# A change to a kernel

A Trainium2 kernel in raw Bass for eight cores. Each change is traced through the code before it is run; then its result is given, and at the end why.

## The reference

~~~python
import math
import jax, jax.numpy as jnp
from jax import lax
D_MODEL = 1024
BATCH = 4
SEQ = 4096
DEPTH = 1
N_META = 16
D_MIX = D_MODEL
D_CONV = D_MIX // 2
D_SSM = D_MIX - D_CONV
CONV_WIDTH = 31
SSM_GROUP = 16
N_SSM_GROUPS = D_SSM // SSM_GROUP
SSM_STATE = 64
N_DIR = 2
D_FF = 4 * D_MODEL
D_IN_PROJ = 2 * D_CONV + D_SSM
DT_MIN = 1e-3
DT_MAX = 1e-1
NORM_EPS = 1e-5
def _rms_norm(x, g):
    xf = x.astype(jnp.float32)
    y = xf * lax.rsqrt(jnp.mean(jnp.square(xf), axis=-1, keepdims=True) + NORM_EPS)
    return (y * g.astype(jnp.float32)).astype(x.dtype)
def _layer_norm(x, g, b):
    xf = x.astype(jnp.float32)
    xc = xf - jnp.mean(xf, axis=-1, keepdims=True)
    y = xc * lax.rsqrt(jnp.mean(jnp.square(xc), axis=-1, keepdims=True) + NORM_EPS)
    return (y * g.astype(jnp.float32) + b.astype(jnp.float32)).astype(x.dtype)
def _conv_module(v, gate, conv_w, conv_b, ln_g, ln_b):
    u = v * jax.nn.sigmoid(gate)
    pad = CONV_WIDTH // 2
    y = lax.conv_general_dilated(
        u, conv_w[:, None, :].astype(u.dtype), window_strides=(1,),
        padding=[(pad, pad)], dimension_numbers=('NWC', 'WIO', 'NWC'),
        feature_group_count=D_CONV)
    y = y + conv_b.astype(u.dtype)
    return jax.nn.silu(_layer_norm(y, ln_g, ln_b))
def _linear_recurrence_op(left, right):
    a_l, b_l = left
    a_r, b_r = right
    return a_r * a_l, a_r * b_l + b_r
def _s5_direction(u, lam_re, lam_im, log_dt, b_re, b_im, c_re, c_im, reverse):
    f32 = jnp.float32
    lam = lax.complex(lam_re.astype(f32), lam_im.astype(f32))
    dt = jnp.exp(log_dt.astype(f32))[:, None]
    lam_bar = jnp.exp(lam * dt)
    b_mat = lax.complex(b_re.astype(f32), b_im.astype(f32))
    b_bar = ((lam_bar - 1.0) / lam)[..., None] * b_mat
    c_mat = lax.complex(c_re.astype(f32), c_im.astype(f32))
    bu = jnp.einsum('gph,blgh->blgp', b_bar, u.astype(jnp.complex64))
    a = jnp.broadcast_to(lam_bar, bu.shape)
    _, states = lax.associative_scan(_linear_recurrence_op, (a, bu), reverse=reverse, axis=1)
    return jnp.einsum('ghp,blgp->blgh', c_mat, states).real
def _s5_mixer(u, lam_re, lam_im, log_dt, b_re, b_im, c_re, c_im, d_skip, glu_w, glu_b):
    bsz, length, _ = u.shape
    uf = u.astype(jnp.float32)
    ug = uf.reshape(bsz, length, N_SSM_GROUPS, SSM_GROUP)
    y = _s5_direction(ug, lam_re[0], lam_im[0], log_dt[0], b_re[0], b_im[0], c_re[0], c_im[0], False)
    for d in range(1, N_DIR):
        y = y + _s5_direction(ug, lam_re[d], lam_im[d], log_dt[d], b_re[d], b_im[d],
                              c_re[d], c_im[d], True)
    y = y.reshape(bsz, length, D_SSM) + d_skip.astype(jnp.float32) * uf
    y = jax.nn.gelu(y).astype(u.dtype)
    return y * jax.nn.sigmoid(y @ glu_w + glu_b)
def setup_inputs(seed: int = 0) -> dict:
    key = jax.random.key(seed)
    ks = jax.random.split(key, 24)
    f32 = jnp.float32
    def nrm(k, shape, scale):
        return jax.random.normal(k, shape, f32) * scale
    ssm_shape = (DEPTH, N_DIR, N_SSM_GROUPS, SSM_STATE)
    n_idx = jnp.arange(SSM_STATE, dtype=f32)
    return {
        'x': nrm(ks[0], (BATCH, SEQ, D_MODEL), 1.0),
        'meta_tokens': nrm(ks[1], (N_META, D_MODEL), 1.0),
        'norm_mix_g': 1.0 + nrm(ks[2], (DEPTH, D_MODEL), 0.01),
        'w_in': nrm(ks[3], (DEPTH, D_MODEL, D_IN_PROJ), D_MODEL ** -0.5),
        'conv_w': nrm(ks[4], (DEPTH, CONV_WIDTH, D_CONV), CONV_WIDTH ** -0.5),
        'conv_b': nrm(ks[5], (DEPTH, D_CONV), 0.01),
        'conv_ln_g': 1.0 + nrm(ks[6], (DEPTH, D_CONV), 0.01),
        'conv_ln_b': nrm(ks[7], (DEPTH, D_CONV), 0.01),
        'ssm_lam_re': -0.5 + nrm(ks[8], ssm_shape, 0.01),
        'ssm_lam_im': math.pi * n_idx + nrm(ks[9], ssm_shape, 0.01),
        'ssm_log_dt': jax.random.uniform(ks[10], (DEPTH, N_DIR, N_SSM_GROUPS), f32,
                                         math.log(DT_MIN), math.log(DT_MAX)),
        'ssm_b_re': nrm(ks[11], (DEPTH, N_DIR, N_SSM_GROUPS, SSM_STATE, SSM_GROUP), (2 * SSM_GROUP) ** -0.5),
        'ssm_b_im': nrm(ks[12], (DEPTH, N_DIR, N_SSM_GROUPS, SSM_STATE, SSM_GROUP), (2 * SSM_GROUP) ** -0.5),
        'ssm_c_re': nrm(ks[13], (DEPTH, N_DIR, N_SSM_GROUPS, SSM_GROUP, SSM_STATE), SSM_STATE ** -0.5),
        'ssm_c_im': nrm(ks[14], (DEPTH, N_DIR, N_SSM_GROUPS, SSM_GROUP, SSM_STATE), SSM_STATE ** -0.5),
        'ssm_d': nrm(ks[15], (DEPTH, D_SSM), 1.0),
        'ssm_glu_w': nrm(ks[16], (DEPTH, D_SSM, D_SSM), D_SSM ** -0.5),
        'ssm_glu_b': nrm(ks[17], (DEPTH, D_SSM), 0.01),
        'w_out': nrm(ks[18], (DEPTH, D_MIX, D_MODEL), D_MIX ** -0.5),
        'norm_ffn_g': 1.0 + nrm(ks[19], (DEPTH, D_MODEL), 0.01),
        'w_ff1': nrm(ks[20], (DEPTH, D_MODEL, D_FF), D_MODEL ** -0.5),
        'w_ff2': nrm(ks[21], (DEPTH, D_FF, D_MODEL), D_FF ** -0.5),
        'norm_final_g': 1.0 + nrm(ks[22], (D_MODEL,), 0.01),
    }
def reference(x, meta_tokens, norm_mix_g, w_in, conv_w, conv_b, conv_ln_g, conv_ln_b,
              ssm_lam_re, ssm_lam_im, ssm_log_dt, ssm_b_re, ssm_b_im, ssm_c_re, ssm_c_im,
              ssm_d, ssm_glu_w, ssm_glu_b, w_out, norm_ffn_g, w_ff1, w_ff2, norm_final_g):
    bsz = x.shape[0]
    meta = jnp.broadcast_to(meta_tokens[None].astype(x.dtype), (bsz, N_META, D_MODEL))
    h = jnp.concatenate([meta, x], axis=1)
    for layer in range(DEPTH):
        z = _rms_norm(h, norm_mix_g[layer])
        p = z @ w_in[layer]
        conv_v = p[..., :D_CONV]
        conv_gate = p[..., D_CONV:2 * D_CONV]
        ssm_u = p[..., 2 * D_CONV:]
        conv_out = _conv_module(conv_v, conv_gate, conv_w[layer], conv_b[layer],
                                conv_ln_g[layer], conv_ln_b[layer])
        ssm_out = _s5_mixer(ssm_u, ssm_lam_re[layer], ssm_lam_im[layer], ssm_log_dt[layer],
                            ssm_b_re[layer], ssm_b_im[layer], ssm_c_re[layer], ssm_c_im[layer],
                            ssm_d[layer], ssm_glu_w[layer], ssm_glu_b[layer])
        mixed = jnp.concatenate([conv_out, ssm_out.astype(conv_out.dtype)], axis=-1)
        h = h + mixed @ w_out[layer]
        z = _rms_norm(h, norm_ffn_g[layer])
        h = h + jnp.square(jax.nn.relu(z @ w_ff1[layer])) @ w_ff2[layer]
    h = _rms_norm(h, norm_final_g)
    return h[:, N_META:, :]
~~~

## The kernel

This version passes the check below. Parts that the changes do not touch are left out, as marked.

~~~python
import numpy as np
from contextlib import ExitStack
import concourse.bass as bass
import concourse.mybir as mybir
from concourse.bass_utils import run_bass_kernel_spmd
F32 = mybir.dt.float32
BF16 = mybir.dt.bfloat16
AF = mybir.ActivationFunctionType
ALU = mybir.AluOpType
class _Op:
    __slots__ = ("eng", "seq", "sigval", "dma", "sem", "target")
class Prog:
# ... lines 13 to 35 left out
    def place(self, key, group, off, size, p0=0, p1=128):
        self.where[key] = (group, off, off + size, p0, p1)
    def _touch(self, k):
# ... lines 39 to 42 left out
        g, a, b, p0, p1 = self.where[k]
        best = {}
        dmas = []
        for k2, (g2, a2, b2, q0, q1) in self.live.items():
            if g2 == g or a2 >= b or a >= b2 or q0 >= p1 or p0 >= q1:
                continue
            self.gone.add(k2)
# ... lines 50 to 103 left out
    def op(self, eng, fn, r=(), w=(), sig=True):
        deps = self._deps(r, w)
        o = _Op()
        o.eng = eng
        o.dma = False
        o.sem = None
        o.target = None
        for d in deps:
            self._wait_op(eng, d)
        ins = fn(self.eng[eng])
        self.eseq[eng] += 1
        o.seq = self.eseq[eng]
        if sig:
            self.ecnt[eng] += 1
            o.sigval = self.ecnt[eng]
            ins.then_inc(self.esem[eng], 1)
            self.esigs[eng].append((o.seq, o.sigval))
            if len(self.esigs[eng]) > 4096:
                del self.esigs[eng][:2048]
        else:
            o.sigval = None
        self._record(o, r, w)
        return o
# ... lines 127 to 153 left out
D = 1024
NOWN = 2048
LT = 4128
NU = 32
def _rows(dram, k0, s):
    return bass.AP(dram.tensor, (8 * k0 + s) * D, [[8 * D, 128], [1, D]])
def _build():
    nc = bass.Bass("TRN2", target_bir_lowering=False, dynamic_dma_scratch_size=4096)
    def din(name, shape):
        return nc.dram_tensor(name, list(shape), F32, kind="ExternalInput").ap()
    xl = din("xl", [LT, D])
    w_in_d = din("w_in", [D, 1536])
    w_out_d = din("w_out", [D, D])
    w_ff1_d = din("w_ff1", [D, 4096])
    w_ff2_d = din("w_ff2", [4096, D])
    glu_w_d = din("glu_w", [512, 512])
    pv_d = din("pv", [128, 20])
# ... lines 171 to 173 left out
    gfin_d = din("gfin", [D])
# ... lines 175 to 180 left out
    out_d = nc.dram_tensor("out", [NOWN, D], F32, kind="ExternalOutput").ap()
# ... lines 182 to 184 left out
    P = Prog(nc)
    rec = [None]
    def op(eng, fn, r=(), w=(), sig=True):
        if rec[0] is None:
            P.op(eng, fn, r, w, sig)
        else:
            rec[0].append((eng, fn, r, w, sig))
    def recorded(fn, *a):
        rec[0] = []
        out = fn(*a)
        got, rec[0] = rec[0], None
        return got, out
    pb = [P.ps("pb%d" % i, [128, 512], F32) for i in range(8)]
    pbk = ["pb%d" % i for i in range(8)]
    UF = 4224
    UO = UF + 16640
    CWO = UO + 16640
    WB2 = CWO + 34816
    WB1 = WB2 + 16384
    VV1 = WB1 + 16384
    VV2 = VV1 + 16384
    ZS = VV2 + 16384
    WIN = ZS + 33280
    SG = WIN + 24576
    UST = SG + 4096
# ... lines 210 to 222 left out
    def sb(name, shape, dt, off):
        t = at(name, shape, dt, off)
        P.place(name, name, off, size(shape, dt))
        return t
    ident = sm("ident", [128, 128], BF16)
    pv = sm("pv", [128, 20], F32)
# ... lines 229 to 241 left out
    pwre = sm("pwre", [128, 17, NU], F32)
    pwim = sm("pwim", [128, 17, NU], F32)
    pxre = sm("pxre", [128, 9, NU], F32)
    pximx = sm("pximx", [128, 9, NU, 2], F32)
    BBO = smp[0]
    bbar = sm("bbar", [128, NU, 2, 16], F32)
    bbf = sm("bbf", [128, NU * 32 + 16], BF16)
    CMO = smp[0]
    cmat = sm("cmat", [128, NU, 2, 16], F32)
    cx = sb("cx", [128, NU, 2, 16], F32, UST)
    assert smp[0] <= 225151, smp[0]
    lsa = sb("lsa", [128, 3, NU], F32, UF)
# ... lines 254 to 260 stand in the diff
    winu = at("winu", [128, 8, 512], BF16, WIN)
    winv = at("winv", [128, 8, 1024], BF16, WIN + 8192)
    for k in range(8):
        P.place("winu%d" % k, "win", WIN + 1024 * k, 1024)
        P.place("winv%d" % k, "win", WIN + 8192 + 2048 * k, 2048)
    wstu = at("wstu", [128, 8, 512], F32, VV1)
    for k in range(4):
        P.place("wstu%d" % k, "wstu", VV1 + 4096 * k, 4096)
    ust = [sb("ust%d" % i, [128, 512], BF16, UST + 1024 * i) for i in range(4)]
# ... lines 270 to 276 stand in the diff
        for q in range(4):
            key = "z%s%d_%d" % (kind, b, q)
            P.place(key, "z%s%d" % (kind, b), ZS + 8192 * slot_of(kind, b), 8192)
    def nr_of(n):
        return 32 if n == 0 else 128
    def load(n):
        kind, b, q = tiles[n]
        xt = XT[xbuf[n]]
        key = "xt%d" % xbuf[n]
        if kind == "sp":
            P.dma("sp", xt[0:16, :], xl[0:16, :], w=[key])
            P.dma("sp", xt[16:32, :], xl[2064:2080, :], w=[key])
        else:
            s, hf = 2 * b + q // 2, q % 2
            P.dma("sp", xt[:], _rows(xl, (260 if kind == "far" else 2) + 128 * hf, s), w=[key])
    def norm_bufs(n):
        return nr_of(n), XT[xbuf[n]], "xt%d" % xbuf[n], ZT[n % 2], "zt%d" % (n % 2), ss[n % 4], "ss%d" % (n % 4)
    def norm_sq(n):
        nr, xt, xk, z, zk, s4, sk = norm_bufs(n)
        op("act", lambda e: e.activation(z[:nr, :], xt[:nr, :], AF.Square, scale=1.0 / 32.0, accum_out=s4[:nr, 0:1]), r=[xk], w=[zk, sk])
    def norm_pow(n):
        nr, xt, xk, z, zk, s4, sk = norm_bufs(n)
        op("pool", lambda e: e.tensor_scalar(s4[:nr, 2:3], s4[:nr, 0:1], 1e-5, None, op0=ALU.add), r=[sk], w=[sk])
        op("pool", lambda e: e.tensor_tensor(s4[:nr, 1:2], s4[:nr, 2:3], mhalf[:nr, 0:1], op=ALU.pow), r=[sk, "mhalf"], w=[sk])
    def norm_z(n):
        nr, xt, xk, z, zk, s4, sk = norm_bufs(n)
        op("act", lambda e: e.activation(z[:nr, :], xt[:nr, :], AF.Identity, scale=s4[:nr, 1:2]), r=[xk, sk], w=[zk])
    def zdst(n):
        kind, b, q = tiles[n]
        if kind == "sp":
            return zsp[:], "zsp"
        return zsl[:, slot_of(kind, b), :, q * 128:(q + 1) * 128], "z%s%d_%d" % (kind, b, q)
# ... lines 309 to 311 left out
        bi = 4
# ... lines 313 to 322 left out
    def zkeys(kind, b):
        return ["zsp"] if kind == "sp" else ["z%s%d_%d" % (kind, b, q) for q in range(4)]
# ... lines 325 to 330 left out
    def tick():
        now[0] += 1
        for fn in due.pop(now[0], []):
            fn()
    def bounce_write(name, src, skey, b, c):
        P.dma("sp", bass.AP(scr[name], 512 * b + c * 128 * 2048, [[2048, 128], [1, 512]]), src, r=[skey], w=["scr_%s%d_%d" % (name, b, c)])
    def bounce_read(name, dst, group, b):
        for s in (2 * b, 2 * b + 1):
            P.dma("sp", dst[16 * s:16 * s + 16, :, :], bass.AP(scr[name], 256 * s, [[2048, 16], [16 * 2048, 32], [1, 256]]),
                  r=["scr_%s%d_%d" % (name, b, c) for c in range(4)], w=["%s_%d" % (group, s)])
# ... lines 341 to 352 left out
    uf = at("uf", [128, 32, 256], BF16, UF)
    uo = at("uo", [128, 32, 260], BF16, UO)
    for s in range(8):
        P.place("uf_%d" % s, "uf", UF, 16384, 16 * s, 16 * s + 16)
        P.place("uo_%d" % s, "uo", UO, 16640, 16 * s, 16 * s + 16)
    for h2 in range(2):
        P.place("uo_x%d" % h2, "uo", UO, 16640)
    ufk = ["uf_%d" % s for s in range(8)]
    uok = ["uo_%d" % s for s in range(8)] + ["uo_x0", "uo_x1"]
    ucnt = [0]
    def u_chunk(kind, b, c, ev):
# ... lines 364 to 367 left out
        bi = 0 if kind == "sp" else i
        for k in range(8):
            op("pe", lambda e, k=k: e.matmul(pb[bi][:, o0:o0 + n], winu[:, k, c * 128:(c + 1) * 128], zrhs(kind, b, k),
                                             start=(k == 0), stop=(k == 7)),
               r=["winu%d" % k] + zkeys(kind, b), w=[pbk[bi]], sig=(k == 7))
# ... lines 373 to 379 left out
        name = "uf" if kind == "far" else "uo"
# ... lines 381 to 386 left out
        if c == 3:
            after(2, lambda: bounce_read(name, uf if kind == "far" else uo[:, :, 2:258], name, b))
    tmpn = [0]
    def lt():
        tmpn[0] += 1
        return sb("lt%d" % tmpn[0], [128, NU], F32, UF + 384 + 128 * tmpn[0])[:], "lt%d" % tmpn[0]
    def tt(eng, o, a, b_, o_, r, w):
        op(eng, lambda e: e.tensor_tensor(o, a, b_, op=o_), r=r, w=w)
    def small(o, a, b_, o_):
        tt("dve", o[0], a[0], b_[0], o_, [a[1], b_[1]], [o[1]])
    def lam_setup():
        lre, lim, ldt = [(lsa[:, q, :], "lsa") for q in range(3)]
        dt, are, th, rr, s, c, t1, t2, t3, a, sre, sim_ = [lt() for _ in range(12)]
        l1 = ((pwre[:, 1, :], "pwre"), (pwim[:, 1, :], "pwim"))
# ... lines 401 to 406 left out
        act(s, th, AF.Sin, scale=1.0 / 32.0)
        act(c, th, AF.Sin, scale=1.0 / 32.0, bias=hpi[:, 0:1])
        for _ in range(5):
            small(t1, c, c, ALU.mult)
# ... lines 411 to 413 left out
            small(c, t1, t2, ALU.subtract)
        op("dve", lambda e: e.memset(pwre[:, 0, :], 1.0), w=["pwre"])
        op("dve", lambda e: e.memset(pwim[:, 0, :], 0.0), w=["pwim"])
        small(l1[0], rr, c, ALU.mult)
        small(l1[1], rr, s, ALU.mult)
        op("dve", lambda e: e.tensor_scalar(a[0], l1[0][0], -1.0, None, op0=ALU.add), r=["pwre"], w=[a[1]])
        small(t1, a, lre, ALU.mult)
        small(t2, l1[1], lim, ALU.mult)
        small(sre, t1, t2, ALU.add)
        small(t1, l1[1], lre, ALU.mult)
        small(t2, a, lim, ALU.mult)
        small(sim_, t1, t2, ALU.subtract)
        small(t1, lre, lre, ALU.mult)
        small(t2, lim, lim, ALU.mult)
        small(t3, t1, t2, ALU.add)
# ... lines 429 to 438 left out
        tt("pool", bbar[:, :, 0, :], bt1[:, :, 0, :], bt2[:, :, 0, :], ALU.subtract, ["bt1", "bt2"], ["bbar"])
        tt("pool", bbar[:, :, 1, :], bt1[:, :, 1, :], bt2[:, :, 1, :], ALU.add, ["bt1", "bt2"], ["bbar"])
        op("pool", lambda e: e.memset(bbf[:, NU * 32:], 0.0), w=["bbf"])
        op("pool", lambda e: e.tensor_copy(bbf[:, 0:NU * 32], bbar[:].rearrange("p u r h -> p (u r h)")), r=["bbar"], w=["bbf"])
        op("pool", lambda e: e.tensor_scalar(cmat[:, :, 1, :], cmat[:, :, 1, :], -1.0, None, op0=ALU.mult), r=["cmat"], w=["cmat"])
        n = 1
        while n < 16:
            cmul("dve", pwre, pwim, 1, n, n)
            n *= 2
    pt1 = sb("pt1", [128, 8, NU], F32, UF + 2048)
    pt2 = sb("pt2", [128, 8, NU], F32, UF + 3072)
    def cmul(eng, re, im, k0, n, kf, dst=None):
# ... lines 451 to 455 left out
        tt(eng, x1, a_re, f_re, ALU.mult, ["pwre"], ["pt1"])
        tt(eng, x2, a_im, f_im, ALU.mult, ["pwim"], ["pt2"])
        tt(eng, re[:, d0:d0 + n, :], x1, x2, ALU.subtract, ["pt1", "pt2"], ["pwre"])
        tt(eng, x1, a_re, f_im, ALU.mult, ["pwre", "pwim"], ["pt1"])
        tt(eng, x2, a_im, f_re, ALU.mult, ["pwre", "pwim"], ["pt2"])
        tt(eng, im[:, d0:d0 + n, :], x1, x2, ALU.add, ["pt1", "pt2"], ["pwim"])
    ptx = [sb("ptx%d" % i, [128, 8, NU], F32, UO + 12288 + 1024 * i) for i in range(2)]
    pq_re = sb("pq_re", [128, 9, NU], F32, UO + 8192)
    pq_im = sb("pq_im", [128, 9, NU], F32, UO + 9344)
    def px_setup():
        eng = "dve"
        def cm(d, n, a, f, last=False):
# ... lines 468 to 477 left out
            tt(eng, pq_im[:, d:d + n, :], yr, yi, ALU.add, ["ptx0", "ptx1"], ["pq_im"])
        op(eng, lambda e: e.tensor_copy(pq_re[:, 0, :], pwre[:, 16, :]), r=["pwre"], w=["pq_re"])
        op(eng, lambda e: e.tensor_copy(pq_im[:, 0, :], pwim[:, 16, :]), r=["pwim"], w=["pq_im"])
# ... lines 481 to 485 left out
        op(eng, lambda e: e.tensor_copy(pxre[:], pq_re[:]), r=["pq_re"], w=["pxre"])
        op(eng, lambda e: e.tensor_scalar(pximx[:, :, :, 0], pq_im[:], -1.0, None, op0=ALU.mult), r=["pq_im"], w=["pximx"])
        op(eng, lambda e: e.tensor_copy(pximx[:, :, :, 1], pq_im[:]), r=["pq_im"], w=["pximx"])
    wb = [at("wb%d" % d, [128, 2, 2, 16, 128], BF16, (WB2, WB1)[d]) for d in range(2)]
    for d in range(2):
        for m in range(2):
            for q in range(4):
                P.place("wb%d_%d_%d" % (d, m, q), "wb%d" % d, (WB2, WB1)[d], 16384)
    wt2 = [[sb("wt%d%d" % (k, r), [128, 8, 4, 16], F32, (UO, UF + 8704)[k] + 2048 * r) for r in range(2)] for k in range(2)]
    wsr = [[sb("wsr%d%d" % (k, i), [128, 4, 2, 8, 16], BF16, (UO, UF + 8704)[k] + 4096 + 2048 * (i if k == 0 else 0)) for i in range(2 - k)]
           for k in range(2)]
    wcnt = [0]
    pwb = [None]
    def wb_batch(d, m, q, st_):
        i = wcnt[0] % 2
# ... lines 501 to 528 stand in the diff
        for pp in range(4):
            for ri in range(2):
                j = pp * 2 + ri
                op("pe", lambda e, pp=pp, ri=ri, j=j: e.transpose(pbv[:, j * 128:(j + 1) * 128], ws[:, pp, ri].rearrange("p s h -> p (s h)"), ident[:]),
                   r=[wk, "ident"], w=[pbk[bi]], sig=(j == 7))
        src = pbv.rearrange("p (a r x) -> p a r x", a=4, r=2)
        dst = wb[d][:, m, :, 4 * q:4 * q + 4, :].rearrange("p r a x -> p a r x")
        op("act", lambda e: e.copy(dst, src), r=[pbk[bi]], w=["wb%d_%d_%d" % (d, m, q)])
# ... lines 537 to 544 stand in the diff
        shape = [128, 4, 17, 16]
        pre = pwre[:, ks, us].rearrange("p k u -> p u k").unsqueeze(3).to_broadcast(shape)
        pim = pwim[:, ks, us].rearrange("p k u -> p u k").unsqueeze(3).to_broadcast(shape)
        cc = [cmat[:, us, r, :].unsqueeze(2).to_broadcast(shape) for r in (ri, 1 - ri)]
        t1, t2 = ct[st_]
        k1, k2 = "cta%d" % st_, "ctb%d" % st_
        tt(eng, t1[:], pre, cc[0], ALU.mult, ["pwre", "cmat"], [k1])
        tt(eng, t2[:], pim, cc[1], ALU.mult, ["pwim", "cmat"], [k2])
        tt(eng, cw[:, us, ri], t1[:], t2[:], (ALU.add, ALU.subtract)[ri], [k1, k2], ["cw%d" % i])
    vf = at("vf", [128, 16, 2, 128], F32, VV1)
    vo = at("vo", [128, NU, 2, 128], F32, VV1)
    for i in range(8):
        P.place("vf%d" % i, "vf", VV1 + 2048 * i, 2048)
    for i in range(16):
        P.place("vo%d" % i, "vo", VV1 + 2048 * i, 2048)
    wbk = [["wb%d_%d_%d" % (d, m, q) for m in range(2) for q in range(4)] for d in range(2)]
    def v_pair(kind, i, bi, ev="act"):
        for x in range(2):
            d = 1 if kind == "far" else x
            pp = 2 * i + x if kind == "far" else i
            for ri in range(2):
                o0 = (x * 2 + ri) * 128
                for m in range(2):
                    for gi in range(2):
                        g = 2 * pp + gi
                        if kind == "far":
                            rhs = uf[:, g, m:m + 255:2]
                        elif d == 0:
                            rhs = uo[:, g, m:m + 255:2]
                        else:
                            rhs = uo[:, g, 4 + m:4 + m + 255:2]
                        first = x == 0 and ri == 0 and m == 0
                        last = x == 1 and ri == 1 and m == 1
# ... lines 578 to 584 stand in the diff
            dst = vf[:, 2 * i:2 * i + 2].rearrange("p u r (j b) -> p (u r) j b", j=8)
            op("act", lambda e: e.copy(dst, src.rearrange("p x (b j) -> p x j b", j=8)), r=[pbk[bi]], w=["vf%d" % i])
            return
        for x in range(2):
            dst = vo[:, 2 * i + x].rearrange("p r (j b) -> p r j b", j=8)
            s2 = src[:, 2 * x:2 * x + 2]
            s2 = (s2 if x == 0 else s2[:, :, ::-1]).rearrange("p x (b j) -> p x j b", j=8)
            if x == 0 or i % 4 == 3:
                op("act", lambda e, dst=dst, s2=s2: e.copy(dst, s2), r=[pbk[bi]], w=["vo%d" % i])
            else:
                op("dve", lambda e, dst=dst, s2=s2: e.tensor_copy(dst, s2), r=[pbk[bi]] + ["vo%d" % i], w=["vo%d" % i])
# ... lines 596 to 610 stand in the diff
        f_im = pi.unsqueeze(3).to_broadcast([128, nu, 2, nb])
        tt(eng, x1, src, f_re, ALU.mult, rk + [kr], [tk[0]])
        tt(eng, x2, swp, f_im, ALU.mult, rk + [ki], [tk[1]])
        tt(eng, dst[0], dst[1], x1, ALU.add, [tk[0]] + dst[2], dst[3])
        tt(eng, dst[0], dst[0], x2, ALU.add, [tk[1]] + dst[3], dst[3])
    def far_reduce(u0, nu, x1t, x2t, tk, eng="dve"):
        fk = ["vf%d" % i for i in range(u0 // 2, (u0 + nu) // 2)]
        V4 = vf[:, u0:u0 + nu].rearrange("p u r (j b) -> p u r b j", j=8)
        def step(src, swp, dst, jpow, nb):
            x1 = x1t[:, 0:nu * 2 * nb].rearrange("p (u r b) -> p u r b", u=nu, r=2)
            x2 = x2t[:, 0:nu * 2 * nb].rearrange("p (u r b) -> p u r b", u=nu, r=2)
            hstep(eng, x1, x2, (dst, dst, fk, fk), src, swp, jpow, nu, nb, fk, fk, tk, tab_far)
        out = []
        for j in range(6, -1, -1):
            out.append(lambda j=j: step(V4[:, :, :, :, j + 1], V4[:, :, ::-1, :, j + 1], V4[:, :, :, :, j], 0, 16))
        for bb in range(2, -1, -1):
            out.append(lambda bb=bb: step(V4[:, :, :, bb + 1::4, 0], V4[:, :, ::-1, bb + 1::4, 0], V4[:, :, :, bb::4, 0], 7, 4))
# ... lines 628 to 633 left out
    def ops_of(fn):
        return recorded(fn)[0]
# ... lines 636 to 640 left out
    class Scan:
        def __init__(self, eng, u0, u1, tmp, ck):
            self.eng, self.u0, self.u1, self.ck = eng, u0, u1, ck
            self.x1, self.x2, self.k1, self.k2 = tmp
# ... lines 645 to 647 left out
        def tab(self, j):
            if self.eng == "dve":
                return pxr_ps[:, j, self.u0:self.u1], pxi_ps[:, j, self.u0:self.u1], "pb5", "pb4"
            return pxre[:, j, self.u0:self.u1], pximx[:, j, self.u0:self.u1], "pxre", "pximx"
        def local(self):
            nu, vk = self.nu, self.vk
            x1, x2 = [t[:, 0:nu * 32].rearrange("p (u r b) -> p u r b", u=nu, r=2) for t in (self.x1, self.x2)]
            for j in range(1, 8):
                dst, src = self.X[:, :, :, j, :], self.X[:, :, :, j - 1, :]
                hstep(self.eng, x1, x2, (dst, dst, vk, vk), src, src[:, :, ::-1, :], 0, nu, 16, vk, vk, (self.k1, self.k2), self.tab)
        def carry(self):
# ... lines 659 to 663 left out
            for b in range(15):
                src, dst, xb = C[:, :, :, b], C[:, :, :, b + 1], self.X[:, :, :, 7, b]
                tt(eng, x1, src, pr.unsqueeze(2).to_broadcast([128, nu, 2]), ALU.mult, [ck, "cx", kr], [self.k1])
                tt(eng, x2, src[:, :, ::-1], pi, ALU.mult, [ck, "cx", ki], [self.k2])
                tt(eng, dst, xb, x1, ALU.add, self.vk + [self.k1], [ck])
                tt(eng, dst, dst, x2, ALU.add, [ck, self.k2], [ck])
        def corr(self, sk, u0, u1):
# ... lines 671 to 676 left out
            for j in range(8):
# ... lines 678 to 681 left out
                tt(eng, x1, C, f_re, ALU.mult, [ck, "cx", kr], [self.k1])
                tt(eng, x2, C[:, :, ::-1, :], f_im, ALU.mult, [ck, "cx", ki], [self.k2])
                tt(eng, dst, dst, x1, ALU.add, [self.k1] + vk, vk)
                tt(eng, S[:, 0::2, :, j, :], dst[:, 0::2], x2[:, 0::2], ALU.add, [self.k2] + vk, [sk])
                tt(eng, S[:, 1::2, :, 7 - j, ::-1], dst[:, 1::2], x2[:, 1::2], ALU.add, [self.k2] + vk, [sk])
    uc = at("uc", [128, 32, 260], BF16, UF)
    for s in range(8):
        P.place("uc_%d" % s, "uc", UF, 16640, 16 * s, 16 * s + 16)
    for h2 in range(2):
        P.place("uc_x%d" % h2, "uc", UF, 16640)
    uck = ["uc_%d" % s for s in range(8)] + ["uc_x0", "uc_x1"]
    usc = [sb("usc%d" % i, [128, 512], BF16, SG + 2048 + 1024 * i) for i in range(2)]
    sgt = sb("sgt", [128, 512], F32, SG)
    def vg_chunk(kind, b, c, banks, between=None):
        n = 32 if kind == "sp" else 512
        for half in range(2):
            bi = banks[half]
            for k in range(8):
                op("pe", lambda e, k=k, bi=bi, half=half: e.matmul(
                    pb[bi][:, 0:n], winv[:, k, (1 - half) * 512 + c * 128:(1 - half) * 512 + (c + 1) * 128], zrhs(kind, b, k),
                    start=(k == 0), stop=(k == 7)),
                   r=["winv%d" % k] + zkeys(kind, b), w=[pbk[bi]], sig=(k == 7))
        gb, vb = banks
        op("act", lambda e: e.activation(sgt[:, 0:n], pb[gb][:, 0:n], AF.Sigmoid), r=[pbk[gb]], w=["sgt"])
        if between is not None:
            between()
        if kind == "sp":
            src = pb[vb][:, 0:32].rearrange("p (k s) -> p k s", k=4)
            sg_ = sgt[:, 0:32].rearrange("p (k s) -> p k s", k=4)
            dst = stsp[:, :, c, :].rearrange("p s k -> p k s")
            op("dve", lambda e: e.tensor_tensor(dst, src, sg_, op=ALU.mult), r=[pbk[vb], "sgt"], w=["stsp"])
            return
        op("dve", lambda e: e.tensor_tensor(usc[c % 2][:], pb[vb][:], sgt[:], op=ALU.mult), r=[pbk[vb], "sgt"], w=["usc%d" % (c % 2)])
        after(1, lambda: bounce_write("uc", usc[c % 2][:], "usc%d" % (c % 2), b, c))
# ... lines 716 to 741 left out
    def strip_copy(i, bi):
# ... lines 743 to 746 left out
        tt("dve", dmsk[:, i, :], pb[bi][:, 240:256], dmsk[:, i, :], ALU.add, [pbk[bi], "dmsk", "rs%d" % i], ["dmsk"])
        tt("dve", dst[:, 240:256], pb[bi][:, 256:272], dmsk[:, i, :], ALU.add, [pbk[bi], "dmsk"], ["rs%d" % i])
    def strips_out():
        for j in range(4):
            for gi in range(2):
                P.dma("sp", bass.AP(srs, (2 * j + gi) * 16 * 496, [[496, 16], [8 * 16 * 496, 4], [1, 496]]),
                      rs[32 * j:32 * j + 16, gi::2, :], r=["rs%d" % i for i in range(gi, 8, 2)], w=["srs%d_%d" % (j, gi)])
    def kf_in():
        for s in range(8):
            P.dma("sp", kf[16 * s:16 * s + 16, :, :], bass.AP(srs, (7 - s) * 16, [[496, 16], [16 * 496, 32], [1, 384]]),
                  r=["srs%d_%d" % (j, gi) for j in range(4) for gi in range(2)], w=["kf_%d" % s])
    cwx = sb("cwx", [128, 32, 40], BF16, WB2 + 10240)
    cdb = [sb("cd%d" % i, [128, 4, 40, 16], BF16, WB2 + 5120 * i) for i in range(2)]
# ... lines 760 to 766 left out
    yv = at("yv", [128, 32, 256], F32, ZS)
    for i in range(16):
        P.place("yv%d" % i, "yv", ZS + 2048 * i, 2048)
    ysq = [sb("ysq%d" % i, [128, 2, 256], F32, (SG, CMO)[i // 2] + 2048 * (i % 2)) for i in range(4)]
    def conv_pair(i, bi):
# ... lines 772 to 779 left out
        for dg in range(2):
            g = 2 * i + dg
            op("act", lambda e, g=g, dg=dg: e.activation(yv[:, g, :], pb[bi][:, 256 * dg:256 * dg + 256], AF.Identity, bias=lnv[:, 0, g:g + 1]),
# ... lines 783 to 789 left out
    mean = sb("mean", [128, 256], F32, BBO)
    var = sb("var", [128, 256], F32, BBO + 1024)
    rstd = sb("rstd", [128, 256], F32, BBO + 2048)
    sil = at("sil", [128, 32, 256], BF16, UF)
    mixc = at("mixc", [128, 4, NOWN], BF16, WIN + 8192)
    mixs = at("mixs", [128, 4, NOWN], BF16, WB2)
    for c in range(4):
        P.place("sil%d" % c, "sil", UF + 4096 * c, 4096)
    def ln_stats(bm, bq):
        mp, rp = pb[4][:, 0:256], pb[5][:, 0:256]
        op("act", lambda e: e.copy(mean[:], pb[bm][:, 0:256]), r=[pbk[bm]], w=["mean"])
        tt("dve", mean[:], mean[:], pb[bm][:, 256:512], ALU.add, [pbk[bm], "mean"], ["mean"])
        tt("dve", var[:], mean[:], mean[:], ALU.mult, ["mean"], ["var"])
        tt("dve", var[:], pb[bq][:, 0:256], var[:], ALU.subtract, [pbk[bq], "var"], ["var"])
        tt("dve", var[:], var[:], pb[bq][:, 256:512], ALU.add, [pbk[bq], "var"], ["var"])
# ... lines 805 to 818 left out
    def ln_silu(i):
        yk = "yv%d" % i
        for dg in range(2):
            g = 2 * i + dg
            op("act", lambda e, g=g: e.activation(sil[:, g, :], yv[:, g, :], AF.Silu, bias=lnv[:, 2, g:g + 1], scale=lnv[:, 1, g:g + 1]),
# ... lines 824 to 832 left out
    for c in range(4):
        for gl in range(8):
            P.place("mixc%d_%d" % (c, gl), "mixc", WIN + 8192 + 4096 * c, 4096, 16 * gl, 16 * gl + 16)
            P.place("mixs%d_%d" % (c, gl), "mixs", WB2 + 4096 * c, 4096, 16 * gl, 16 * gl + 16)
    gs = at("gs", [128, 32, 256], BF16, VV1)
    for c in range(4):
        P.place("gs%d" % c, "gs", VV1 + 4096 * c, 4096)
    def ssm_out(pp0, banks, stk):
# ... lines 841 to 844 left out
        for gi in range(2):
            for dp in range(2):
# ... lines 847 to 850 left out
                mm(gi, full, kf[:, g, 128:256], uo[:, g, 2:258], kfk + uok, first=dp == 0)
                mm(gi, odd, kf[:, g, 256:384], uo[:, g, 2:258:2], kfk + uok)
                mm(gi, even, kf[:, g, 0:128], uo[:, g, 3:258:2], kfk + uok)
        for dp in range(2):
            pp = pp0 + dp
            n = 0
            for d in range(2):
                u = 2 * pp + d
# ... lines 859 to 871 left out
    gluw = sb("gluw", [128, 4, 512], BF16, UST)
    gsg = [sb("gsg%d" % i, [128, 512], F32, SG + 2048 * i) for i in range(2)]
    msk = [["mixs%d_%d" % (c, gl) for gl in range(8)] for c in range(4)]
    mck = [["mixc%d_%d" % (c, gl) for gl in range(8)] for c in range(4)]
# ... lines 876 to 881 left out
    def glu_post(b, banks):
        for m in range(4):
            i = m % 2
            op("act", lambda e, m=m, i=i: e.activation(gsg[i][:], pb[banks[m]][:], AF.Sigmoid, bias=pv[:, 16 + m:17 + m]),
               r=[pbk[banks[m]], "pv"], w=["gsg%d" % i])
            sl = mixs[:, m, b * 512:(b + 1) * 512]
            tt("dve", sl, sl, gsg[i][:], ALU.mult, ["gsg%d" % i, pbk[banks[3]]] + msk[m], ["mixg%d_%d" % (m, b)])
    wout = sb("wout", [128, 8, D], BF16, VV2)
    h = at("h", [128, 16, D], F32, UF)
    for i in range(16):
        P.place("h%d" % i, "h", UF + 4096 * i, 4096)
# ... lines 893 to 895 left out
    zt2 = [sb("zt2_%d" % i, [128, D], BF16, ZS + 24576 + 2048 * i) for i in range(2)]
    sq2 = sb("sq2", [128, D], BF16, ZS + 28672)
    w1c = [sb("w1c%d" % i, [128, 8, 512], BF16, (WIN, ZS + 8192)[i]) for i in range(2)]
    w2c = [sb("w2c%d" % i, [128, 4, D], BF16, ZS + 16384 * i) for i in range(2)]
# ... lines 900 to 904 left out
    def outproj(t):
        for half in range(2):
            pi_ = OPB[t % 3][half]
            for k in range(8):
                src = mixc if k < 4 else mixs
                keys = mck[k] if k < 4 else ["mixg%d_%d" % (k - 4, t // 4)]
# ... lines 911 to 914 left out
    def resid_add(t):
        for half in range(2):
            pi_ = OPB[t % 3][half]
            sl = h[:, t, half * 512:(half + 1) * 512]
            tt("dve", sl, sl, pb[pi_][:, :], ALU.add, ["h%d" % t, pbk[pi_]], ["h%d" % t])
    def rms(t, junk_ap, jk):
        s4, sk = ss[t % 4], "ss%d" % (t % 4)
        op("act", lambda e: e.activation(junk_ap, h[:, t, :], AF.Square, accum_out=s4[:, 0:1]), r=["h%d" % t], w=[jk, sk])
        op("act", lambda e: e.activation(s4[:, 1:2], s4[:, 0:1], AF.Sqrt, bias=epst[:, 0:1], scale=1.0 / D), r=[sk, "epst"], w=[sk])
        op("dve", lambda e: e.reciprocal(s4[:, 2:3], s4[:, 1:2]), r=[sk], w=[sk])
        return s4, sk
    def norm2(t):
        s4, sk = rms(t, sq2[:], "sq2")
        op("act", lambda e: e.activation(zt2[t % 2][:], h[:, t, :], AF.Identity, scale=s4[:, 2:3]), r=["h%d" % t, sk], w=["zt2_%d" % (t % 2)])
    def trans2(t):
        bi = 4 + t % 2
# ... lines 931 to 934 left out
        g3 = pv[:, 8:16].unsqueeze(2).to_broadcast([128, 8, 128])
        tt("dve", zf[:, :, t * 128:(t + 1) * 128], pbv.rearrange("p (k t) -> p k t", t=128), g3, ALU.mult, [pbk[bi], "pv"], ["zf%d" % t])
    hid = [sb("hid%d" % i, [128, 4, 512], BF16, (SG, UST)[i]) for i in range(2)]
    for i in range(2):
        for f in range(4):
            P.place("hid%d_%d" % (i, f), "hid%d" % i, (SG, UST)[i] + 1024 * f, 1024)
    rl = [sb("rl%d" % i, [128, 512], F32, PWO + 2048 * i) for i in range(2)]
    gfin = sb("gfin", [128, D], F32, CMO)
# ... lines 943 to 946 left out
    def ffn_hidden(step):
        fc, b = step // 4, step % 4
        hb = step % 2
        for f in range(4):
# ... lines 951 to 958 left out
            tt("pool", hid[hb][:, f, :], rl[rb][:], rl[rb][:], ALU.mult, ["rl%d" % rb], ["hid%d_%d" % (hb, f)])
    def ffn_out(step):
        fc, b = step // 4, step % 4
        hb = step % 2
        for ti in range(4):
            t = b * 4 + ti
            for half in range(2):
                pi_ = 4 + cnts["o"] % 4
                cnts["o"] += 1
                for f in range(4):
                    op("pe", lambda e, f=f, half=half: e.matmul(pb[pi_][:, :], hid[hb][:, f, ti * 128:(ti + 1) * 128],
                                                               w2c[fc % 2][:, f, half * 512:(half + 1) * 512],
                                                               start=(f == 0), stop=(f == 3)),
                       r=["w2c%d" % (fc % 2)] + ["hid%d_%d" % (hb, i) for i in range(4)], w=[pbk[pi_]], sig=(f == 3))
                sl = h[:, t, half * 512:(half + 1) * 512]
                tt("dve", sl, sl, pb[pi_][:, :], ALU.add, ["h%d" % t, pbk[pi_]], ["h%d" % t])
    def final_norm(t):
# ... lines 976 to 978 left out
        P.dma("sp", bass.AP(out_d.tensor, (8 * 128 * (t % 2) + t // 2) * D, [[8 * D, 128], [1, D]]), h[:, t, :], r=["h%d" % t],
              w=["out%d" % t], final=True)
    P.dma("act", lsa[:], lam_d, w=["lsa"])
    P.dma("act", pv[:], pv_d, w=["pv"])
    for n in range(4):
        load(n)
    P.dma("sp", braw[:], b_d, w=["braw"])
    for k in range(0, 8, 2):
        P.dma("sp", wstu[:, k:k + 2, :], w_in_v[:, k:k + 2, 1024:1536], w=["wstu%d" % (k // 2)])
# ... lines 988 to 999 left out
    def winv_scale(k):
        op("dve", lambda e: e.tensor_scalar(winv[:, k, :], wstv[k // 2 % 2][:, k % 2, :], pv[:, k:k + 1], None, op0=ALU.mult),
           r=["wstv%d" % (k // 2 % 2), "pv"], w=["winv%d" % k])
    def misc():
        op("dve", lambda e: e.tensor_copy(maskb[:], maskf[:]), r=["maskf"], w=["maskb"])
        for i in range(8):
            tt("dve", dmsk[:, i, :], maskf[:], dcol[:, i:i + 1].to_broadcast([128, 16]), ALU.mult, ["maskf", "dcol"], ["dmsk"])
    bg = []
    def push(fn, cost):
        got, _ = recorded(fn)
        for g in got:
            bg.append((cost if g[0] == "dve" else 0, g, None))
    def pump(budget):
# ... lines 1013 to 1024 stand in the diff
        if g[0] == "pool":
            cq.append(g)
        else:
            P.op(*g)
    for n in range(2):
# ... lines 1030 to 1043 stand in the diff
            if not cq and cw_list:
                cq.extend(recorded(cw_quad, *cw_list.pop(0), "pool", st_)[0])
            if cq:
                P.op(*cq.pop(0))
    def do_wb(st_):
        d, m, q = wb_list.pop(0)
        got, fin = recorded(wb_batch, d, m, q, st_)
        for g in got:
# ... lines 1052 to 1072 stand in the diff
        if kind != "sp" and q == 3:
# ... lines 1074 to 1081 stand in the diff
            P.dma("sp", blk[:], blk_d, w=["blk"])
        if n < 17:
            if n in (4, 5, 9, 10):
                winv_load((4, 5, 9, 10).index(n))
            if n in (7, 8, 12, 13):
                for k in range(2):
# ... lines 1088 to 1132 stand in the diff
        cw_pump(2, 1)
        tick()
    tick()
    hst[-1]()
    special_put(uo, "uo")
    for c in range(4):
        vg_chunk("sp", 0, c, (1, 5) if c % 2 else (0, 4))
    special_bounce("c")
    for i, v in enumerate(range(16)):
        v_pair("own", v, (2, 3, 6, 7)[i % 4], "act" if i % 2 else "dve")
    pst1 = at("pst1", [128, 448], F32, WB2 + 12800)
    pst2 = at("pst2", [128, 448], F32, WB2 + 14592)
    P.place("pst1", "pst1", WB2 + 12800, 1792)
# ... lines 1146 to 1154 left out
    op("dve", lambda e: e.tensor_copy(pxi_ps, pximx[:, 0:8]), r=["pximx"], w=["pb4"])
    op("dve", lambda e: e.tensor_copy(pxr_ps, pxre[:, 0:8]), r=["pxre"], w=["pb5"])
    op("dve", lambda e: e.tensor_copy(mask_ps, maskf[:]), r=["maskf"], w=["pb5"])
    tmp = (pb[6], pb[7], "pb6", "pb7")
# ... lines 1159 to 1162 left out
    def vpump(n):
        for _ in range(n):
            if dq:
                P.op(*dq.pop(0))
    nb = 0
    while vq:
        vg_chunk(*vq.pop(0), ((0, 1), (2, 3))[nb % 2], lambda: vpump(10))
# ... lines 1170 to 1181 left out
    for i in range(16):
# ... lines 1183 to 1187 left out
        for _ in range(8):
            if corr:
                P.op(*corr.pop(0))
# ... lines 1191 to 1248 left out
def _core_inputs(inp, b, half):
# ... lines 1250 to 1252 left out
    z16 = np.zeros((16, D), f32)
# ... lines 1254 to 1264 left out
    pv = np.concatenate([col(inp["norm_mix_g"][0]), col(inp["norm_ffn_g"][0]), col(inp["ssm_glu_b"][0])], axis=1)
# ... lines 1266 to 1284 left out
    out = {
# ... lines 1286 to 1291 left out
        "pv": pv,
# ... lines 1293 to 1305 left out
def kernel(**inputs):
# ... lines 1307 to 1312 left out
    out = np.empty((4, 4096, D), np.float32)
# ... lines 1314 to 1320 left out
~~~

## The check

Each version is built for the chip and then run in the instruction-level simulator with its race detector on. The run must end, and the outputs must be finite and agree with the reference within bounds. A version can fail by a data race, a semaphore race, a deadlock, NaN or inf, wrong values, a read of memory that it has not written, or a refusal by the build. The simulator fills memory that was never written with NaN and refuses most reads of bytes that still belong to an earlier tile. The race detector takes semaphore waits and drains, with what follows from them, as order. Queue order serves between TensorE's matmuls and transposes, except in the row-tile case below; on another engine it does not order a compute instruction's write after an earlier compute instruction's read, whatever the distance. It also counts as data races, when nothing orders them, two engines on one PSUM bank and 32-partition quadrant, reads included; two matmuls from different row tiles of one tiling mode into one bank and quadrant; and two Pool instructions in which different Q7 cores both read or both write the same 16 partitions, the cores being counted from each operand's start partition. A wait on an engine's compute instruction covers its earlier compute instructions. Most reads of SBUF or PSUM bytes last written under another tensor's name are refused, padding included.

## Change 1, to the kernel above

~~~diff
--- before.py
+++ after.py
@@ -254,7 +254,7 @@
     braw = sb("braw", [128, NU, 2, 16], F32, UF + 4096)
     bt1 = sb("bt1", [128, NU, 2, 16], F32, UF + 8192)
     bt2 = sb("bt2", [128, NU, 2, 16], F32, UF + 12288)
-    XT = [sb("xt%d" % i, [128, D], F32, VV2 + 4096 * i if i < 3 else UO + 12288) for i in range(4)]
+    XT = [sb("xt%d" % i, [128, D], F32, VV2 + 4096 * i if i < 3 else SG) for i in range(4)]
     ZT = [sb("zt%d" % i, [128, D], BF16, VV2 + 12288 + 2048 * i) for i in range(2)]
     zsl = at("zsl", [128, 4, 8, 512], BF16, ZS)
     zsp = sb("zsp", [128, 8, 32], BF16, ZS + 32768)
@@ -270,7 +270,7 @@
     w_in_v = w_in_d.rearrange("(k p) n -> p k n", p=128)
     tiles = [("sp", 0, 0)] + [("far", b, q) for b in range(4) for q in range(4)] + \
             [("own", b, q) for b in range(4) for q in range(4)]
-    xbuf = [n % 4 if n < 17 else (n - 16) % 3 for n in range(33)]
+    xbuf = [n % 4 for n in range(33)]
     def slot_of(kind, b):
         return b % 2 if kind == "far" else (b + 2) % 4
     for kind, b in [("far", i) for i in range(4)] + [("own", i) for i in range(4)]:
@@ -501,28 +501,25 @@
         wcnt[0] += 1
         j = i if st_ == 0 else 0
         ws, wk = wsr[st_][j], "wsr%d%d" % (st_, j)
-        pwv = pb[7][:].rearrange("p (r k u) -> p r k u", r=2, k=16)
-        if pwb[0] != d:
-            pwb[0] = d
-            op("dve", lambda e: e.tensor_copy(pwv[:, 0], pwre[:, 0:16, d::2]), r=["pwre"], w=["pb7"])
-            op("dve", lambda e: e.tensor_copy(pwv[:, 1], pwim[:, 0:16, d::2]), r=["pwim"], w=["pb7"])
-        if d == 0:
-            k1 = 15 - 8 * m
-            ks = slice(k1, k1 - 8 if k1 >= 8 else None, -1)
-        else:
-            ks = slice(8 * m, 8 * m + 8)
+        pwv = pb[7][:, 0:256].rearrange("p (r k u) -> p r k u", r=2, k=8)
+        p0 = 8 * m if d == 1 else 8 * (1 - m)
+        if pwb[0] != (d, m):
+            pwb[0] = (d, m)
+            op("dve", lambda e: e.tensor_copy(pwv[:, 0], pwre[:, p0:p0 + 8, d::2]), r=["pwre"], w=["pb7a"])
+            op("dve", lambda e: e.tensor_copy(pwv[:, 1], pwim[:, p0:p0 + 8, d::2]), r=["pwim"], w=["pb7a"])
+        ks = slice(None, None, -1) if d == 0 else slice(0, 8)
         pre = pwv[:, 0, ks, 4 * q:4 * q + 4].unsqueeze(3).to_broadcast([128, 8, 4, 16])
         pim = pwv[:, 1, ks, 4 * q:4 * q + 4].unsqueeze(3).to_broadcast([128, 8, 4, 16])
         bb = [bbar[:, 8 * q + d:8 * q + d + 7:2, r, :].unsqueeze(1).to_broadcast([128, 8, 4, 16]) for r in range(2)]
         t1 = [pb[2 + r][:].rearrange("p (s a h) -> p s a h", s=8, a=4) for r in range(2)]
         for r in range(2):
-            tt("dve", t1[r], pre, bb[r], ALU.mult, ["pb7", "bbar"], [pbk[2 + r]])
+            tt("dve", t1[r], pre, bb[r], ALU.mult, ["pb7a", "bbar"], [pbk[2 + r]])
         for r in range(2):
-            tt("dve", wt2[st_][r][:], pim, bb[1 - r], ALU.mult, ["pb7", "bbar"], ["wt%d%d" % (st_, r)])
+            tt("dve", wt2[st_][r][:], pim, bb[1 - r], ALU.mult, ["pb7a", "bbar"], ["wt%d%d" % (st_, r)])
         for r in range(2):
             tt("dve", ws[:, :, r].rearrange("p a s h -> p s a h"), t1[r], wt2[st_][r][:], (ALU.subtract, ALU.add)[r],
                [pbk[2 + r], "wt%d%d" % (st_, r)], [wk])
-        return lambda: wb_rows(d, m, q, ws, wk)
+        return (lambda: wb_rows(d, m, q, ws, wk)), wk
     def wb_rows(d, m, q, ws, wk):
         bi = 6
         pbv = pb[bi][:].bitcast(BF16)
@@ -537,8 +534,8 @@
     cw = at("cw", [128, NU, 2, 17, 16], BF16, CWO)
     for i in range(8):
         P.place("cw%d" % i, "cw", CWO + 8704 * (i % 4), 8704)
-    ct = [(sb("cta%d" % k, [128, 4, 17, 16], F32, (VV1, UF)[k]), sb("ctb%d" % k, [128, 4, 17, 16], F32, (VV1, UF)[k] + 4352))
-          for k in range(2)]
+    ct = [(sb("cta%d" % k, [128, 4, 17, 16], F32, (VV1, UF, ZS + 7680)[k]), sb("ctb%d" % k, [128, 4, 17, 16], F32, (VV1, UF, ZS + 7680)[k] + 4352))
+          for k in range(3)]
     def cw_quad(i, ri, eng, st_):
         d, us = i // 4, slice(8 * (i % 4) + i // 4, 8 * (i % 4) + i // 4 + 7, 2)
         ks = slice(0, 17) if d == 0 else slice(16, None, -1)
@@ -578,7 +575,7 @@
                         op("pe", lambda e, pp=pp, d=d, ri=ri, gi=gi, m=m, o0=o0, rhs=rhs, first=first, last=last: e.matmul(
                             pb[bi][64 * gi:64 * gi + 64, o0:o0 + 128], wb[d][:, m, ri, pp, 64 * gi:64 * gi + 64], rhs,
                             start=first, stop=last, skip_group_check=True, tile_position=(0, 64 * gi)),
-                           r=["wb%d_%d_%d" % (d, m, pp // 4)] + (ufk if kind == "far" else uok), w=[pbk[bi]],
+                           r=["wb%d_%d_%d" % (d, m, pp // 4)] + (ufk if kind == "far" else uok), w=[pbk[bi]] + (["pb7a", "pb7b"] if bi == 7 else []),
                            sig=last and gi == 1)
         src = pb[bi][:].rearrange("p (x k) -> p x k", x=4)
         if kind == "far":
@@ -596,15 +593,15 @@
     pxi_ps = pb[4][:].rearrange("p (j u r) -> p j u r", j=8, r=2)
     pxr_ps = pb[5][:, 0:256].rearrange("p (j u) -> p j u", j=8)
     mask_ps = pb[5][:, 256:272]
-    fr_ps = pb[7][:, 0:48].rearrange("p (j u) -> p j u", j=3)
-    fi_ps = pb[7][:, 48:144].rearrange("p (j u r) -> p j u r", j=3, r=2)
+    fr_ps = pb[7][:, 256:304].rearrange("p (j u) -> p j u", j=3)
+    fi_ps = pb[7][:, 304:400].rearrange("p (j u r) -> p j u r", j=3, r=2)
     def far_tab():
         for k, j in enumerate((0, 7, 8)):
-            op("dve", lambda e, k=k, j=j: e.tensor_copy(fr_ps[:, k], pxre[:, j, 1::2]), r=["pxre"], w=["pb7"])
-            op("dve", lambda e, k=k, j=j: e.tensor_copy(fi_ps[:, k], pximx[:, j, 1::2, :]), r=["pximx"], w=["pb7"])
+            op("dve", lambda e, k=k, j=j: e.tensor_copy(fr_ps[:, k], pxre[:, j, 1::2]), r=["pxre"], w=["pb7b"])
+            op("dve", lambda e, k=k, j=j: e.tensor_copy(fi_ps[:, k], pximx[:, j, 1::2, :]), r=["pximx"], w=["pb7b"])
     def tab_far(jpow):
         k = (0, 7, 8).index(jpow)
-        return fr_ps[:, k], fi_ps[:, k], "pb7", "pb7"
+        return fr_ps[:, k], fi_ps[:, k], "pb7b", "pb7b"
     def hstep(eng, x1, x2, dst, src, swp, jpow, nu, nb, rk, wk, tk, tab):
         pr, pi, kr, ki = tab(jpow)
         f_re = pr.unsqueeze(2).unsqueeze(3).to_broadcast([128, nu, 2, nb])
@@ -1013,12 +1010,14 @@
         while bg and budget > 0:
             c, g, fin = bg.pop(0)
             budget -= c
+            while late and any(k == late[0][1] for k in g[3]):
+                late.pop(0)[0]()
             P.op(*g)
             if fin is not None:
                 late.append(fin)
     def winu_scale():
         for k in range(8):
-            op("dve", lambda e, k=k: e.tensor_scalar(winu[:, k, :], wstu[:, k, :], pv[:, k:k + 1], None, op0=ALU.mult),
+            op("act", lambda e, k=k: e.activation(winu[:, k, :], wstu[:, k, :], AF.Identity, scale=pv[:, k:k + 1]),
                r=["wstu%d" % (k // 2), "pv"], w=["winu%d" % k])
     cq = []
     for g in recorded(lam_setup)[0]:
@@ -1030,14 +1029,14 @@
         norm_sq(n)
         norm_pow(n)
     norm_z(0)
-    push(winu_scale, 500)
+    wuq = recorded(winu_scale)[0]
     NT = len(tiles)
     loaded = set()
     late = []
     uq = []
     vq = []
     nv = 0
-    wb_list = [(1, m, q) for q in range(4) for m in range(2)] + [(0, m, q) for q in range(4) for m in range(2)]
+    wb_list = [(1, m, q) for m in range(2) for q in range(4)] + [(0, m, q) for m in (1, 0) for q in range(4)]
     cw_list = [(i, ri) for i in (4, 5, 6, 7, 0, 1, 2, 3) for ri in range(2)]
     def cw_pump(cnt, st_):
         for _ in range(cnt):
@@ -1052,21 +1051,21 @@
             bg.append((690, g, fin if g is got[-1] else None))
     for n in range(NT):
         kind, b, q = tiles[n]
-        ahead = [m for m in (n + 3, n + 4) if 4 <= m < NT and m not in loaded and (m < 17 or m <= n + 3)]
-        for m in ahead:
-            if m < 17 or m - 3 <= n:
-                loaded.add(m)
-                load(m)
+        if n + 4 < NT:
+            load(n + 4)
         trans(n, "act" if n % 2 or n < 7 else "dve")
         if n + 1 < NT:
             norm_z(n + 1)
         if n + 2 < NT:
             norm_sq(n + 2)
         while late:
-            late.pop(0)()
+            late.pop(0)[0]()
         if uq:
             kd, ub, c = uq.pop(0)
             u_chunk(kd, ub, c, "act")
+        if n in (2, 3):
+            for g in wuq[4 * (n - 2):4 * (n - 2) + 4]:
+                P.op(*g)
         if n == 4:
             for c in range(4):
                 u_chunk("sp", 0, c, "act")
@@ -1074,8 +1073,8 @@
             uq += [(kind, b, c) for c in range(4)]
             if kind == "own":
                 vq += [(kind, b, c) for c in range(4)]
-        if n == 21:
-            push(px_setup, 180)
+        if n == 17:
+            push(px_setup, 350)
             push(misc, 100)
         if n == 12:
             P.dma("sp", lnv[:], lnv_d, w=["lnv"])
@@ -1088,45 +1087,48 @@
                     winv_scale(2 * (7, 8, 12, 13).index(n) + k)
             if n >= 5 and wb_list and len(bg) < 4 and (len(wb_list) > 8 or n > 13):
                 do_wb(0)
-            pump(3600 if n in (7, 8, 12, 13) else 4200)
+            pump(1500 if n in (7, 8, 12, 13) else 2900 if n % 2 == 0 else 3600)
             cw_pump(2 if n < 5 or n % 2 else 1, 0)
         else:
-            if 0 < n < 22:
-                cw_pump(2 if n < 21 else len(cq), 0)
-            if n < 25 and len(bg) < 4 and wb_list:
+            if n < 25:
+                if n in (20, 24):
+                    while cq:
+                        P.op(*cq.pop(0))
+                else:
+                    cw_pump(2 if n % 2 else 1, 0 if n < 20 else 2)
+            if n < 24 and len(bg) < 4 and wb_list:
                 do_wb(0)
             if 22 <= n < 26:
                 for _ in range(2):
                     v_pair("far", nv, 6)
                     nv += 1
                 if nv == 8:
-                    assert not wb_list
                     push(far_tab, 100)
                     hst = far_reduce(0, 16, pb[2], pb[3], ("pb2", "pb3"))
                     for f in hst[:-1]:
                         push(f, 650)
             if n >= 26:
-                cw_pump(2, 1)
-            if vq and n >= 22 and n % 2 == 0:
-                vg_chunk(*vq.pop(0), (1, 5))
+                cw_pump(2 if n % 2 else 1, 1)
             if n >= 26 and len(bg) < 4 and wb_list:
                 do_wb(1)
-            pump(4200)
+            pump(3600 if n < 26 else 4800)
         if n + 2 < NT:
             norm_pow(n + 2)
         tick()
     while uq:
         u_chunk(*uq.pop(0), "act")
+        if wb_list and len(bg) < 4:
+            do_wb(1)
         pump(2500)
-        cw_pump(2, 1)
+        cw_pump(1, 1)
         tick()
     nv = 0
-    while bg or late or wb_list or cw_list or cq or nv < 3:
+    while bg or late or wb_list or cw_list or cq or nv < 4:
         while late:
-            late.pop(0)()
+            late.pop(0)[0]()
         if wb_list and len(bg) < 4:
             do_wb(1)
-        if vq and nv < 3:
+        if vq and nv < 4:
             vg_chunk(*vq.pop(0), (1, 5))
         nv += 1
         pump(3500)
~~~

### Trace

1. Hunks in order.
- `XT[3]` moves from `UO + 12288` to `SG` (4096 bytes); `xbuf` becomes `n % 4`.
- `wb_batch`: the power table in bank 7 halves to columns 0:256, holds one `(d, m)`, key `pb7a`; it returns a pair with `wk`.
- `ct` gains a third pair at `ZS + 7680`.
- `v_pair` on bank 7 also writes `pb7a`, `pb7b`; the far tables move to columns 256:400, key `pb7b`.
- `pump` runs a late `wb_rows` before its `wsr` is rewritten.
- `winu_scale` moves from DVE to ACT, issued at n = 2, 3.
- `wb_list` is ordered by m.
- Loads become `load(n + 4)`; `px_setup` and `misc` move from n = 21 to 17; pump budgets, cw stages and vg placement change.

2. X buffers. At n = 0, `load(4)` writes xt0. Its readers are `norm_sq(0)` and `norm_z(0)`, both issued before the loop. At n = 15, `load(19)` writes xt3; `norm_z(15)` was issued in iteration 14 and `norm_sq(15)` in 13. At n = 28, `load(32)` refills xt0, and `norm_z(28)` came in 27. Each load declares `w=[key]`, so the wait follows. Loads 0 to 3 come first and 4 to 32 once each: none is missing.

3. Does another buffer live in SG meanwhile? The printed owners are `sgt` (SG to SG+2048) and `usc` (SG+2048 to SG+4096), used only by `vg_chunk`, then `ysq`, `gsg`, `hid` later. The loop's `vg_chunk(*vq.pop(0), (1, 5))` is removed; the first is now in the tail after n = 32. The last xt3 reader is `norm_z(31)`, at n = 30. SG+4096 is UST, so the size fits. Left-out lines could place something more there; none is seen.

4. Table contents. For d = 1, `p0 = 8 * m` and order 0..7, as before. For d = 0, m = 0: p0 = 8 reversed gives 15..8; m = 1: p0 = 0 reversed gives 7..0. The old slices were 15..8 and 7..0. The view is 2·8·16 = 256 columns, and both copy sides are [128, 8, 16]. Reload occurs when `(d, m)` changes, recorded in list order and popped first-in first-out, so each batch sees its own table.

5. Bank 7 keys. Until the own pairs, printed bank-7 traffic is DVE only: tables and their reads. One engine gives no bank collision, and a VectorE instruction still has one PSUM tensor input (`pre` against SBUF `bb`; `f_re` against SBUF `src`). The first printed PE write to bank 7 is `v_pair("own", 3, 7)`, whose `w` carries `pb7`, `pb7a`, `pb7b`, so it waits on the far-table reads up to `hst[-1]()`. Later `tmp` uses key `pb7`, which those matmuls wrote. Are unplaced keys allowed? `mixg%d_%d` and `scr_...` are keys with no printed `place`, so the form is not new. The bank variable `i` of `u_chunk` is in left-out lines, but any PE write there would have destroyed the old persistent table too.

6. Are the eight d = 1 batches complete before far pairs at n = 22? Ops are 690 each; 3600 pops 6, 2900 pops 5, 1500 pops 3. A batch has 6 ops, 8 with a reload. Left in bg:
- n=5: 8, then 2. n=6: 8, then 3. n=7: 9, then 6. n=8: 3.
- n=9: 9, then 3. n=10: 3+8=11, then 6. n=11: 0.
- n=12: 6, then 3. n=13: 9, then 6. n=14: 1. n=15 (eighth batch): 7, then 1.
- n=16: ninth (d = 0) adds 8, leaving 4.

The eighth finishes at n = 16. Its `wb_rows` runs from `late` at n = 17, before the pairs.

7. Stage-0 scratch against `uo`. `wt0*` and `wsr0*` sit in UO to UO+8192, `pq` to UO+10496, `ptx` at UO+12288. Own block 0 finishes at n = 20, its chunks run at 21 to 24, and `after(2, ...)` fires in the tick ending n = 25. At n = 17 bg is 4 plus px plus 9 misc ops. The px body is partly left out; five lines stand where its multiplies would be, so about 35 ops at 350 is an estimate. Then 17 pops 4 + 3, 18 and 19 pop 11 each, 20 finishes px, 21 finishes misc. n = 22 and 23 each queue 6 ops and pop 6. The last `wb_rows` runs at n = 24. The `n < 24` guard and the tick at 25 leave margin for a longer px. Stage 1 starts no earlier than n = 26, in UF.

8. Moving px early: does it hit xt3 at UO+12288? xt3 left that place in this same change, so no.

9. `ct[2]` covers ZS+7680 to ZS+16384, across slots 0 and 1. Far block 3 in slot 1 is pushed at n = 16; its chunks run at 17, 18, 19, 20. Stage 2 starts at 21, because n = 20 only drains stage-0 leftovers. The next occupant of slot 0 is own block 2, first `trans` at n = 25. At n = 24 `while cq` drains, and n = 25 has no cw_pump. Own blocks 0 and 1 start at ZS+16384, just past. No stale access.

10. `ct[0]` in VV1 against `vf`: the n = 20 drain ends stage 0 before the first `vf` write at n = 22. `ct[1]` in UF begins at n = 26, after the eighth far pair at n = 25, and stage-1 scratch in UF no earlier. The last far `bounce_read` fires at the end of n = 21, before the pairs.

11. `wstu` also lies in VV1, under `cta0`. ACT reads it at n = 2 and 3. By then cw_pump has popped two ops at each of n = 0, 1, 2: six. The lam queue has five printed pool ops, and the `bt1`, `bt2` products in left-out lines precede them; whether they are pool ops cannot be read. If they are, seven or more ops keep `cta0` behind n = 3, though narrowly. The `winu` writes precede the first u_chunk at n = 4. Identity with a per-partition `scale` and bf16 output is a form `norm_z` uses, and the Trainium skill's ScalarE page gives scale as a `[128,1]` operand.

12. The `late` pairs. All three printed pops use `[0]`. Stage 0 alternates wsr00 and wsr01, so the oldest late entry is the one overwritten next. Stage 1 has only wsr10; in `while uq` a second batch pops the first's rows before its write. The tail's condition includes `late`, `wb_list`, `bg`, so d = 0 weights are finished before the own pairs. Removing `assert not wb_list` fits the five d = 0 batches then pending.

13. vg. Sixteen chunks enter vq; four go in the tail, one per tick, so `usc[c % 2]` is written out before reuse. Twelve go in the later `while vq`, whose tail lines are left out. Own blocks keep four distinct zsl slots until `yv`.

14. Weighing: no printed access fails. The riskiest new one is `ct[2]` over the z slots, closed by `while cq:` at n in (20, 24). Remaining doubt lies in unseen placements in SG, the lam queue length and the px length. A pass is forecast; a stale-tile refusal is the likeliest alternative.

Verdict before the run: it passes the check (chance of passing: 80 in 100).

### Result

The version passed the check. It also gave the right result on a Trainium2 chip.

## Why change 1 passed

A near version gave wrong values:

~~~text
output 0 (4, 4096, 1024): relative error 2.744e-02 (under 2e-2 is asked for); farthest at (0, 2253, 770): -0.12883400917053223 for -0.3757143020629883
~~~

From that version to this one:

~~~diff
--- before.py
+++ after.py
@@ -520,5 +520,5 @@
             tt("dve", ws[:, :, r].rearrange("p a s h -> p s a h"), t1[r], wt2[st_][r][:], (ALU.subtract, ALU.add)[r],
                [pbk[2 + r], "wt%d%d" % (st_, r)], [wk])
-        return lambda: wb_rows(d, m, q, ws, wk)
+        return (lambda: wb_rows(d, m, q, ws, wk)), wk
     def wb_rows(d, m, q, ws, wk):
         bi = 6
@@ -1011,4 +1011,6 @@
             c, g, fin = bg.pop(0)
             budget -= c
+            while late and any(k == late[0][1] for k in g[3]):
+                late.pop(0)[0]()
             P.op(*g)
             if fin is not None:
@@ -1058,5 +1060,5 @@
             norm_sq(n + 2)
         while late:
-            late.pop(0)()
+            late.pop(0)[0]()
         if uq:
             kd, ub, c = uq.pop(0)
@@ -1124,5 +1126,5 @@
     while bg or late or wb_list or cw_list or cq or nv < 4:
         while late:
-            late.pop(0)()
+            late.pop(0)[0]()
         if wb_list and len(bg) < 4:
             do_wb(1)
~~~

The easiest place to break is the reuse of `wsr10`, the single stage-1 staging buffer. A batch's last two DVE ops fill it, but its PE transposes, `wb_rows`, are only put in `late` and issued afterwards. The change adds `do_wb(1)` to `while uq`, a loop whose printed lines never drain `late`.

With four chunks left, each `pump(2500)` pops four ops of 690. From an empty `bg` and six-op batches: trip 1 leaves 2, trip 2 adds 6 and finishes the first batch, leaving 4, and trip 3 finishes the second batch. It would write `wsr10` while the first batch's rows are still in `late`. The starting count depends on left-out lines, so that exact trip is an example.

`while late and any(k == late[0][1] for k in g[3])` issues the old transposes first. The rule comes from the code: `op` takes dependencies from accesses already issued, so a read issued too late is ordered correctly after the wrong write.

The near version lacks this line. Its transposes put a later batch's weights in an earlier batch's place in `wb[d]`: finite values and no race, matching `relative error 2.744e-02`. The message names only the output, so it does not show which two batches met. The kernel before the change had no `do_wb` in `while uq`, and its tail drained `late` at the start of each trip.

The trace in hindsight. The forecast was right. Step 12 decided it: "in `while uq` a second batch pops the first's rows before its write" is the needed closure, though step 14 ranked `ct[2]` as riskier. Step 6's batch counts, step 7's pops, step 9's bytes and slots and step 13's twelve chunks were recounted and hold. Step 7's length of about 35 for `px_setup` and step 11's count of pool ops before `cta0` rested on left-out lines; steps 3 and 13 also leaned on them. The pass settles the open doubts for the simulator: unseen placements in SG, the queue ahead of `cta0`, and the px length. The chip gave the right result in its own run.

To carry over. When a change moves work into a loop that defers the consumer of a staging buffer, check that the consumer is issued before the next write to that buffer; dependency tracking in issue order cannot restore a value already replaced.
